# A change to a kernel

A Trainium2 kernel in Tile for eight cores. Each change is traced through the code before it is run; then its result is given, and at the end why.

## The inputs

From the reference program:

~~~python
D_MODEL = 1024
BATCH = 1
SEQ = 1024
DEPTH = 1
NSA_HEADS = 8
NSA_KV_GROUPS = 2
NSA_HEAD_DIM = 64
NSA_REP = NSA_HEADS // NSA_KV_GROUPS
NSA_BRANCHES = 3
CMP_STRIDE = 16
CMP_BLOCK = 2 * CMP_STRIDE
CMP_HIDDEN = 2 * NSA_HEAD_DIM
SLC_BLOCK = 64
SLC_TOPK = 8
WINDOW = 512
Q_BLOCK = 128
RET_HEADS = 4
RET_HEAD_DIM = 128
RET_CHUNK = 128
N_BRANCH = 2
BRANCH_WIDTH = NSA_HEADS * NSA_HEAD_DIM
D_FF = -(-8 * D_MODEL // (3 * 256)) * 256
EPS = 1e-6
NEG_INF = -1e9
FORCE_BONUS = 1e4
Q_W = NSA_HEADS * NSA_HEAD_DIM
KV_W = NSA_BRANCHES * 2 * NSA_KV_GROUPS * NSA_HEAD_DIM
NSA_GATE_W = NSA_HEADS * NSA_BRANCHES
RET_W = 4 * RET_HEADS * RET_HEAD_DIM
MERGE_W = N_BRANCH * D_MODEL
N_IN = Q_W + KV_W + NSA_GATE_W + RET_W + MERGE_W
kernel_name = 'hybrid_nsa_retention_block'
_drawn_inputs = setup_float32
def setup_float32(seed: int = 0) -> dict:
    key = jax.random.key(0)
    ks = jax.random.split(key, 16)
    f32 = jnp.float32
    def nrm(k, shape, scale):
        return jax.random.normal(k, shape, f32) * scale
    def gain(k, shape):
        return 1.0 + 0.01 * jax.random.normal(k, shape, f32)
    L, dh = DEPTH, NSA_HEAD_DIM
    return {
        'x': jax.random.normal(ks[0], (BATCH, SEQ, D_MODEL), f32),
        'norm1_g': gain(ks[1], (L, D_MODEL)),
        'w_in': nrm(ks[2], (L, D_MODEL, N_IN), D_MODEL ** -0.5),
        'nsa_q_norm': gain(ks[3], (L, dh)),
        'nsa_k_norm': gain(ks[4], (L, NSA_BRANCHES, dh)),
        'cmp_pe': nrm(ks[5], (L, 2, CMP_BLOCK, dh), 0.1),
        'cmp_w1': nrm(ks[6], (L, 2, CMP_BLOCK, dh, CMP_HIDDEN), (CMP_BLOCK * dh) ** -0.5),
        'cmp_w2': nrm(ks[7], (L, 2, CMP_HIDDEN, dh), CMP_HIDDEN ** -0.5),
        'ret_gn_g': gain(ks[8], (L, RET_HEADS, RET_HEAD_DIM)),
        'w_branch': nrm(ks[9], (L, N_BRANCH, BRANCH_WIDTH, D_MODEL), BRANCH_WIDTH ** -0.5),
        'w_out': nrm(ks[10], (L, D_MODEL, D_MODEL), D_MODEL ** -0.5),
        'norm2_g': gain(ks[11], (L, D_MODEL)),
        'ffn_w_gate': nrm(ks[12], (L, D_MODEL, D_FF), D_MODEL ** -0.5),
        'ffn_w_up': nrm(ks[13], (L, D_MODEL, D_FF), D_MODEL ** -0.5),
        'ffn_w_down': nrm(ks[14], (L, D_FF, D_MODEL), D_FF ** -0.5),
    }
def setup_float32(seed=0):
    import zlib
    import numpy as np
    out = dict(_drawn_inputs(seed))
    spreads = {}
    factors = {'norm1_g': 6.837,
     'nsa_q_norm': 8.0,
     'nsa_k_norm': 8.0,
     'cmp_pe': 3.299,
     'ret_gn_g': 8.0,
     'norm2_g': 8.0}
    for name, (base, spread) in spreads.items():
        noise = np.random.default_rng([zlib.crc32(name.encode()), seed]).standard_normal(out[name].shape)
        drawn = base * np.exp(spread * noise) if base else spread * noise
        out[name] = jnp.asarray(drawn.astype(out[name].dtype))
    for name, factor in factors.items():
        out[name] = (out[name] * factor).astype(out[name].dtype)
    return out
def setup_inputs():
    return {k: jnp.asarray(v).astype(jnp.bfloat16) for k, v in setup_float32(0).items()}
~~~

## The kernel

This version passes the check below. Parts that the changes do not touch are left out, as marked.

~~~python
import numpy as np
import ml_dtypes
import concourse.bass as bass
from concourse import mybir
BF = mybir.dt.bfloat16
F32 = mybir.dt.float32
AF = mybir.ActivationFunctionType
OP = mybir.AluOpType
AX = mybir.AxisListType
NEG = -1e9
EPS = 1e-6
def input_shard_spec():
    return {"x": (None, ("core_a", "core_b", "hbm"), None)}
def _tables():
# ... lines 15 to 18 left out
    for pid in range(8):
        g, j, r = pid // 4, pid % 4, pid // 2
        gam = 1.0 - 2.0 ** (-5.0 - r)
        F = [np.stack([np.full(128, gam ** 128.0), (h2 == 0) * 1.0, (h2 == 1) * 1.0], 1)]
# ... lines 23 to 47 left out
        A = np.zeros((128, 4, 2, 32))
# ... lines 49 to 67 left out
def kernel(tc, ins, outs):
    from contextlib import ExitStack
    nc = tc.nc
    V, S, G, T = nc.vector, nc.scalar, nc.gpsimd, nc.tensor
# ... lines 72 to 86 left out
    with es:
        cst = es.enter_context(tc.sbuf_pool(name="cst", bufs=1, side="left"))
        per = es.enter_context(tc.sbuf_pool(name="per", bufs=1, side="right", reuse_waits="tile"))
        ps = es.enter_context(tc.psum_pool(name="ps", bufs=1))
        S.preload_act_table_set("natural_log_exp_and_others")
        ld = nc.sync.dma_start
        stream = []
        Sync = mybir.DependencyInfo(mybir.DependencyClass.Sync, mybir.DependencyReason.DATA)
        gate = []
        def sdma(out, in_):
            ins_ = ld(out=out, in_=in_)
            if gate:
                tc.add_manual_dep(ins_.ins, gate.pop().ins.name, Sync, reason="send first")
            if len(stream) >= 3:
                tc.add_manual_dep(ins_.ins, stream[-3].ins.name, Sync, reason="pace")
            stream.append(ins_)
# ... lines 103 to 106 left out
        rings = [(per, "w8", 9)]
        def w8(shape):
            p_, tag, n = rings[-1]
            return p_.tile(shape, BF, name=tag, tag=tag, bufs=n)
        def bank(tag="S"):
            return ps.tile([128, 512], F32, name=tag, tag=tag, bufs=2)
        def bankb(tag="tr"):
            return ps.tile([128, 1024], BF, name=tag, tag=tag, bufs=1)
        def bank1(tag="acc"):
            return ps.tile([128, 512], F32, name=tag, tag=tag, bufs=1)
        rab = cst.tile([128, 8, 32], F32, name="rab")
        rq = cst.tile([128, 8, 256], BF, name="rq")
        KT = [cst.tile([96, 1024], BF, name=f"KT{b}") for b in range(2)]
        vaug = cst.tile([128, 8, 194], BF, name="vaug")
# ... lines 121 to 125 left out
        cc = es2.enter_context(tc.collective(replica_groups=groups, shared_outs=[rab[:], rq[:], KTr[0], KTr[1], vaug[:], rret[:], rr[:], ry[:]], sems=7))
        a2a = "R p S f -> S p R f"
# ... lines 128 to 130 left out
        at_ = attp.__enter__()
        early = tc.sbuf_pool(name="early", bufs=1, side="right")
        ep = early.__enter__()
        g1B = ep.tile([128, 1024], BF, name="g1B")
        sdma(g1B[:], ins["norm1_g"][0].partition_broadcast(128))
        cbp = cst.tile([128, NP], BF, name="cbp")
        ld(out=cbp[:], in_=cpd[:, :])
        def wcols(c0, n):
            t_ = w8([128, 8, n])
            if n > 256:
                wdma(t_[:], win[:, :, c0:c0 + n])
# ... lines 142 to 147 stand in the diff
        ld(out=gq[:, 0:1], in_=ins["nsa_q_norm"][0].rearrange("(d o) -> d o", o=1))
# ... lines 149 to 161 stand in the diff
            ld(out=KT[b][64:96, :], in_=kad[:, 0:1024])
        ld(out=KC[64:96, :], in_=kad[:, 1024:1088])
        ld(out=QT[1][64:96].rearrange("p a b c d -> p (a b c d)"), in_=qad[ds(pid, 1), :, :].rearrange("o p c -> p (o c)"))
        cb = at_.tile([128, NB], BF, name="cb")
        sdma(cb[:], cbd[ds(pid, 1), :, :].rearrange("o p c -> p (o c)"))
        w2 = at_.tile([128, 2, 64], BF, name="w2")
        ld(out=w2[:], in_=ins["cmp_w2"][0].rearrange("v f d -> f v d"))
        kdec = cst.tile([128, 4], F32, name="kdec")
        ld(out=kdec[:], in_=kdd[:, :])
        cf = at_.tile([128, NF], F32, name="cf")
        ld(out=cf[:], in_=cfd[ds(pid, 1), :, :].rearrange("o p c -> p (o c)"))
        gn = cst.tile([128, 4], BF, name="gn")
        ld(out=gn[:], in_=ins["ret_gn_g"][0].rearrange("r e -> e r"))
# ... lines 175 to 181 left out
        Ainit = cb[:, 1148:1212]
        rowok = cf[:, 195:199]
        fold = cf[:, 199:327]
        ident = cbp[:, 0:128]
# ... lines 186 to 192 left out
        vmt = ep.tile([128, 8, 194], BF, name="vm")
        vm = vmt[:, :, 0:130].rearrange("p s (b d) -> p s b d", b=2)
# ... lines 195 to 197 left out
        def rs_(t_):
            S.activation(t_, t_, AF.Ln, bias=eps[0:t_.shape[0], :])
            S.activation(t_, t_, AF.Exp, scale=-0.5)
# ... lines 201 to 205 left out
        hT = cst.tile([128, 8, 128], BF, name="hT")
# ... lines 207 to 214 left out
        def rowproj(w, n, tag="Z"):
            pt = bank(tag)
            for k in range(8):
                T.matmul(pt[:, 0:n], lhsT=hT[:, k], rhs=w[:, k, 0:n], start=(k == 0), stop=(k == 7))
            return pt
        def colproj(pt, w, c):
            for k in range(8):
                T.matmul(pt[:, c * 128:(c + 1) * 128], lhsT=w[:, k, c * 128:(c + 1) * 128], rhs=hT[:, k], start=(k == 0), stop=(k == 7))
        kg = cst.tile([64, 3], F32, name="kg")
# ... lines 224 to 229 stand in the diff
        qsm = ep.tile([128, 8], F32, name="qsm")
        qh = ep.tile([128, 8, 64], BF, name="qh")
        S.activation(qsq[:], pqv, AF.Square, scale=0.125)
        V.tensor_reduce(qsm[:], qsq[:], AX.X, OP.add)
        rs_(qsm[:])
        pkvb = rowproj(wkv, 512)
        for n in range(2):
            V.tensor_tensor(qh[:, n * 4:n * 4 + 4], pqv[:, n * 4:n * 4 + 4], qsm[:, n * 4:n * 4 + 4].unsqueeze(2).to_broadcast([128, 4, 64]), OP.mult)
        pkv = pkvb[:].rearrange("p (b v g d) -> p b v g d", b=2, v=2, g=2)
# ... lines 239 to 247 stand in the diff
                for h2 in range(2):
                    c = hp * 2 + h2
                    T.transpose(tqs[gg][0:64, c * 128:(c + 1) * 128], qh[:, gg * 4 + h2 * 2 + hp, :], ident)
        qmv = qm[:].rearrange("p (g a b) (h i) -> p g a b h i", g=2, a=2, h=4)
        for jl in range(2):
            for gg in (1, 0):
                src = tqs[gg][0:64, 0:512].rearrange("p (h b i) -> p h b i", h=4, b=2)
# ... lines 255 to 271 stand in the diff
                src = tks[b][0:64, gg * 128:(gg + 1) * 128].unsqueeze(1).to_broadcast([64, 4, 128])
                if b:
                    S.activation(km[:, b, gg * 4:(gg + 1) * 4, :], src, AF.Copy, scale=kg[:, b + 1:b + 2])
                else:
                    V.tensor_scalar(km[:, b, gg * 4:(gg + 1) * 4, :], src, kg[:, b + 1:b + 2], None, OP.mult)
        nk = 0
# ... lines 278 to 324 stand in the diff
            wdma(t_[:], ins["w_branch"][0, n].rearrange("(k p) d -> p k d", p=128))
            wbr.insert(0, t_)
        wo = []
        for n in range(2):
            t_ = w8([128, 4, 1024])
# ... lines 330 to 336 stand in the diff
            return 4 if b < 5 else 2
        fgu = []
        def load_gu(n):
            b, i = n // 2, n % 2
            W = len_(b) * 128
# ... lines 342 to 355 stand in the diff
                        S.copy(rmv[:, :, hf, 0, :], src)
# ... lines 357 to 381 stand in the diff
            S.activation(ze[:], zc[:], AF.Exp, scale=-1.0)
            S.activation(ze[:], ze[:], AF.Ln, bias=one[:])
            if n == 0:
                S.activation(ze[:], ze[:], AF.Exp, scale=-1.0)
                G.tensor_tensor(ze[:], zc[:], ze[:], OP.mult)
                G.tensor_tensor(sgr[:], ze[:].rearrange("p (r c) -> p r c", r=4), gn[:].unsqueeze(2).to_broadcast([128, 4, 128]), OP.mult)
            else:
                S.activation(gz[:, (n - 1) * 4:n * 4].rearrange("p a b -> p (a b)"), ze[:], AF.Exp, scale=-1.0)
        A = at_.tile([128, 2, 4, 2, 32], BF, name="A")
        gt = at_.tile([128, 4, 2, 3], F32, name="gt")
        gtv = gt[:].rearrange("p s a b -> p s (a b)")
        rqv = rq[:].rearrange("p (s b) f -> p s b f", b=2)[:, :, ds((pid // 2) % 2, 1), :]
        def qt_copy(b):
            V.tensor_copy(QT[b][0:64].rearrange("p s a b i -> p s (a b i)"), rqv[0:64].rearrange("p s o f -> p s (o f)"))
        for b in (1, 0):
            V.tensor_copy(A[:, b].rearrange("p s h c -> p s (h c)"), Ainit.unsqueeze(1).to_broadcast([128, 4, 64]))
        gav = vaug[:].rearrange("p (s b) f -> p s b f", b=2)[:, :, ds((pid // 2) % 2, 1), :]
# ... lines 399 to 404 stand in the diff
            sgv = tg[:, 0:48].rearrange("p (s h c) -> p s h c", s=4, h=2)
            V.tensor_scalar(gtv, sgv[:, :, 0, :], hm0, None, OP.mult)
            V.scalar_tensor_tensor(gtv, sgv[:, :, 1, :], hm1, gtv, OP.mult, OP.add)
        ovb = cbp[0:63, 128:144]
        ya = at_.tile([128, 4, 2, 64], F32, name="ya")
        VC = at_.tile([64, 64], BF, name="VC")
        cm = at_.tile([128, 8], F32, name="cm")
        ce = at_.tile([128, 504], F32, name="ce")
# ... lines 413 to 419 stand in the diff
            hid = at_.tile([128, 2, 63], F32, name="hid")
            hv = hid0[:].rearrange("p (v a) n -> p v a n", a=2)
            V.tensor_tensor(hid[:], hv[:, :, 0, 0:63], hv[:, :, 1, 1:64], OP.add)
            ge = at_.tile([128, 2, 63], F32, name="ge")
            V.tensor_tensor(ge[:], hid[:], hid[:], OP.mult)
            V.tensor_scalar(ge[:], ge[:], 0.044715, 1.0, OP.mult, OP.add)
            V.tensor_tensor(ge[:], ge[:], hid[:], OP.mult)
            V.tensor_scalar(ge[:], ge[:], -2.0 * 0.7978845608028654, 43.0, OP.mult, OP.min)
            cs_["hid"], cs_["ge"] = hid, ge
        def cmp1b():
            ge = cs_["ge"]
            S.activation(ge[:], ge[:], AF.Exp)
            S.activation(ge[:], ge[:], AF.Ln, bias=one[:])
            S.activation(ge[:], ge[:], AF.Exp, scale=-1.0)
        def cmp1c():
            hg = at_.tile([128, 2, 63], BF, name="hg")
            V.tensor_tensor(hg[:], cs_["hid"][:], cs_["ge"][:], OP.mult)
            pc = bank1()
            for kv in range(2):
                T.matmul(pc[0:63, kv * 64:(kv + 1) * 64], lhsT=hg[:, kv, :], rhs=w2[:, kv, :], start=True, stop=True)
            cs_["pc"] = pc
        def cmp2a():
            pc = cs_["pc"]
            kcs = at_.tile([64, 1], F32, name="kcs")
            kcj = at_.tile([64, 64], F32, name="kcj")
            S.activation(kcj[0:63, :], pc[0:63, 0:64], AF.Square, scale=0.125, accum_out=kcs[0:63, :])
            rs_(kcs[0:63, :])
            kch = at_.tile([64, 64], BF, name="kch")
            V.tensor_scalar(kch[0:63, :], pc[0:63, 0:64], kcs[0:63, :], None, OP.mult)
            V.tensor_copy(VC[0:63, :], pc[0:63, 64:128])
            cs_["kch"] = kch
        def cmp3():
            tkc = bankb()
            T.transpose(tkc[0:64, 0:63], cs_["kch"][0:63, :], ident[0:63, 0:63])
            V.tensor_scalar(KC[0:64, 0:63], tkc[0:64, 0:63], kg[:, 0:1], None, OP.mult)
        def cmp4a():
            pS = bank("T")
            for s in range(4):
                for hp in range(2):
                    c = (s * 2 + hp) * 63
                    T.matmul(pS[:, c:c + 63], lhsT=QT[1][0:66, s, hp], rhs=KC[0:66, 0:63], start=True, stop=False)
                    T.matmul(pS[:, c:c + 63], lhsT=ident, rhs=cmask[:, s], start=False, stop=True)
            pSv = pS[:, 0:504].rearrange("p (a n) -> p a n", a=8)
            V.tensor_reduce(cm[:], pSv, AX.X, OP.max)
            V.tensor_tensor(cev, pSv, cm[:].unsqueeze(2).to_broadcast([128, 8, 63]), OP.subtract)
        def cmp4b():
            S.activation(ce[:], ce[:], AF.Exp)
        def cmp4c():
            V.tensor_reduce(cm[:], cev, AX.X, OP.add)
            V.reciprocal(cm[:], cm[:])
            V.tensor_tensor(cm[:].rearrange("p (s h) -> p s h", s=4), cm[:].rearrange("p (s h) -> p s h", s=4), rowok.unsqueeze(2).to_broadcast([128, 4, 2]), OP.mult)
            cp = at_.tile([128, 8, 64], BF, name="cp")
            V.tensor_tensor(cp[:, :, 0:63], cev, cm[:].unsqueeze(2).to_broadcast([128, 8, 63]), OP.mult)
            cs_["cp"] = cp
        def cmp5():
            tPs = [bankb(), bank("Z")[:].bitcast(BF)]
            for n in range(2):
                for a in range(4):
                    T.transpose(tPs[n][0:63, a * 128:(a + 1) * 128], cs_["cp"][:, n * 4 + a, 0:63], ident)
            for n in range(2):
                (S.copy if n else V.tensor_copy)(PTc[0:63, 2 * n:2 * n + 2].rearrange("p a b c d -> p (a b c d)"), tPs[n][0:63, 0:512])
        def cmp6a():
            pI = bank("Z")
            for s in range(4):
                for hp in range(2):
                    T.matmul(pI[:, s * 16:(s + 1) * 16], lhsT=PTc[0:63, s, hp], rhs=ovb, start=(hp == 0), stop=(hp == 1))
# ... lines 486 to 492 stand in the diff
            irep = at_.tile([128, 4, 16], F32, name="irep")
            for s in range(4):
                V.max(out=t8[:, s], in_=imp[:, s])
            for s in range(4):
                V.match_replace(out=irep[:, s], in_to_replace=t8[:, s], in_values=imp[:, s], imm_value=-3e38)
            V.tensor_tensor(imp[:], imp[:], irep[:], OP.is_equal)
            V.tensor_scalar(A[:, 0, :, :, 3:19], imp[:].unsqueeze(2).to_broadcast([128, 4, 2, 16]), NEG, None, OP.mult)
# ... lines 500 to 508 left out
        def aug_write(b, s0, s1):
            tA = bankb()
            for s in range(s0, s1):
                for hp in range(2):
                    c = (s * 2 + hp) * 128
                    T.transpose(tA[64:96, c:c + 128], A[:, b, s, hp, :], ident)
            S.copy(QT[b][64:96, s0:s1].rearrange("p a b c d -> p (a b c d)"), tA[64:96, s0 * 256:s1 * 256])
        yT = cst.tile([128, 8, 128], BF, name="yT")
        pm = at_.tile([128, 2, 4, 2, 4], F32, name="pm")
        def kgroups(b, s):
            return list(range(0, s + 1)) if b == 0 else list(range(max(0, s - 2), s + 1))
        def mask_of(b, s, kq):
            return 0 if kq == s else (1 if (b == 1 and kq == s - 2) else None)
        def max_group(b, s, m):
            kq = kgroups(b, s)[m]
            K = 83 if b == 0 else 67
            pt = bank("S")
            mk = mask_of(b, s, kq)
            for hp in range(2):
                T.matmul(pt[:, hp * 256:(hp + 1) * 256], lhsT=QT[b][0:K, s, hp], rhs=KT[b][0:K, kq * 256:(kq + 1) * 256], start=True, stop=(mk is None))
                if mk is not None:
                    T.matmul(pt[:, hp * 256:(hp + 1) * 256], lhsT=ident, rhs=mrow[mk], start=False, stop=True)
# ... lines 531 to 537 stand in the diff
            K = 83 if b == 0 else 67
            if m == 0:
                PTs[b, s] = at_.tile([128, 4, 2, 256], BF, name="PT", tag="PT", bufs=3)
            pt = bank("T")
            mk = mask_of(b, s, kq)
            for kt in range(2):
                T.matmul(pt[:, kt * 256:(kt + 1) * 256], lhsT=KT[b][0:K, kq * 256 + kt * 128:kq * 256 + (kt + 1) * 128], rhs=QT[b][0:K, s], start=True, stop=(mk is None))
                if mk is not None:
                    T.matmul(pt[:, kt * 256:(kt + 1) * 256], lhsT=ident, rhs=mT[mk][:, kt, :].unsqueeze(1).to_broadcast([128, 4, 64]), start=False, stop=True)
            S.activation(PTs[b, s][:, m].rearrange("p a b -> p (a b)"), pt[:], AF.Exp)
        def att_pv(b, s):
# ... lines 549 to 551 left out
            for hp in range(2):
                for m, kq in enumerate(kgs):
                    for kt in range(2):
                        T.matmul(po[:, hp * 65:(hp + 1) * 65], lhsT=PT[:, m, kt, hp * 128:(hp + 1) * 128], rhs=vaug[:, kq * 2 + kt, b * 65:(b + 1) * 65],
                                 start=(m == 0 and kt == 0), stop=(m == len(kgs) - 1 and kt == 1))
            pov = po[:, 0:130].rearrange("p (h d) -> p h d", h=2)
            cd = at_.tile([128, 2], F32, name="cd", tag="cd", bufs=2)
            V.reciprocal(cd[:], pov[:, :, 64])
            V.tensor_tensor(cd[:], cd[:], gt[:, s, :, b + 1], OP.mult)
            if b == 1:
                V.tensor_tensor(ya[:, s], pov[:, :, 0:64], cd[:].unsqueeze(2).to_broadcast([128, 2, 64]), OP.mult)
# ... lines 563 to 580 stand in the diff
        st = at_.tile([128, 8, 128], F32, name="st")
        stb = at_.tile([128, 8, 128], BF, name="stb")
        qdT = at_.tile([128, 8, 128], BF, name="qdT")
        kr = at_.tile([128, 8, 128], BF, name="kr")
        def ret1():
            G.tensor_tensor(qdT[:], rv4[:, :, 0, :], qdB.unsqueeze(1).to_broadcast([128, 8, 128]), OP.mult)
            tk = bankb()
            for c in range(8):
                T.transpose(tk[:, c * 128:(c + 1) * 128], rv4[:, c, 1, :], ident)
            S.copy(kr[:].rearrange("p a b -> p (a b)"), tk[:])
        rst = []
        def ret2a():
            for n in range(2):
                pt = bank("Z")
                rst.append(pt)
                for c in range(n * 4, min(n * 4 + 4, 7)):
                    T.matmul(pt[:, (c % 4) * 128:(c % 4 + 1) * 128], lhsT=kr[:, c], rhs=rv4[:, c, 3, :], start=True, stop=True)
        def ret2b():
            for c in range(7):
                src = rst[c // 4][:, (c % 4) * 128:(c % 4 + 1) * 128]
                if c == 0:
                    V.tensor_copy(st[:, 1], src)
                else:
                    V.scalar_tensor_tensor(st[:, c + 1], st[:, c], gC, src, OP.mult, OP.add)
            G.tensor_copy(stb[:, 1:8], st[:, 1:8])
        ret_at = []
        def ret3(n):
            pt = bank("Z")
            for c in range(4):
                T.matmul(pt[:, c * 128:(c + 1) * 128], lhsT=rv4[:, n * 4 + c, 1, :], rhs=rv4[:, n * 4 + c, 0, :], start=True, stop=True)
            at = at_.tile([128, 4, 128], BF, name="at", tag="at", bufs=2)
            V.tensor_tensor(at[:], pt[:].rearrange("p (c i) -> p c i", c=4), DT.unsqueeze(1).to_broadcast([128, 4, 128]), OP.mult)
            ret_at.append(at)
        def ret4(n):
# ... lines 615 to 621 left out
            if n == 1:
                inc = cc.remote_dma_broadcast_einops(rr[:], oT[:], remote_sem=cc.sems[5], rearrange=a2a)
                cc.wait_inc(cc.sems[5], inc, acquire=[rr[:]])
        yr = cst.tile([128, 4, 128], BF, name="yr")
        yrf = yr[:].rearrange("p a b -> p (a b)")
        yc = cst.tile([128, 512], F32, name="yc")
        yR = cst.tile([128, 4, 128], BF, name="yR")
        def gn1():
            rv = rr[:].rearrange("p (r h) f -> p r h f", h=2)
            V.tensor_tensor(yr[:], rv[:, :, 0], rv[:, :, 1], OP.add)
# ... lines 632 to 640 stand in the diff
            S.activation(yrs[:], pv[:], AF.Ln, bias=eps[:])
            S.activation(yrs[:], yrs[:], AF.Exp, scale=-0.5)
            V.tensor_tensor(yc[:], yc[:], yrs[:], OP.mult)
            V.tensor_tensor(yR[:].rearrange("p a b -> p (a b)"), yc[:], sgr[:].rearrange("p a b -> p (a b)"), OP.mult)
        def free_early():
# ... lines 646 to 790 stand in the diff
            pt = bank("Z")
            for k in range(8):
                T.matmul(pt[:], lhsT=mx[:, k], rhs=wo[k // 4][:, k % 4, n * 512:(n + 1) * 512], start=(k == 0), stop=(k == 7))
            V.tensor_tensor(x2[:, n * 512:(n + 1) * 512], x_t[:, n * 512:(n + 1) * 512], pt[:], OP.add)
            junk = lp.tile([128, 512], BF, name="junk2", tag="junk2", bufs=1)
            S.activation(junk[:], x2[:, n * 512:(n + 1) * 512], AF.Square, scale=1.0 / 32, accum_out=x2s[:, n:n + 1])
        r2 = lp.tile([128, 1], F32, name="r2")
        V.tensor_tensor(r2[:], x2s[:, 0:1], x2s[:, 1:2], OP.add)
# ... lines 799 to 826 left out
        every = [per.tile([128, 8, 512], BF, name="w8", tag="w8", bufs=9) for n in range(2)]
        orr = outs[0][0].rearrange("(r p) d -> p r d", p=128)
        for n in range(2):
# ... lines 830 to 836 left out
            with tc.collective(replica_groups=groups, shared_outs=[every[n][:]], sems=1) as c2:
                (sem,) = c2.sems
                inc = c2.remote_dma_broadcast_einops(every[n][:], ot[:], remote_sem=sem, repeat="R p f -> S p R f")
                c2.wait_inc(sem, inc, acquire=[every[n][:]])
            for hf in range(2):
                nc.sync.dma_start(out=orr[:, hf * 4:(hf + 1) * 4, n * 512:(n + 1) * 512], in_=every[n][:, hf * 4:(hf + 1) * 4, :])
~~~

## The check

Each version is built for the chip and then run in the instruction-level simulator with its race detector on. The run must end, and the outputs must be finite and agree with the reference within bounds. A version can fail by a data race, a semaphore race, a deadlock, NaN or inf, wrong values, a read of memory that it has not written, or a refusal by the build. The simulator fills memory that was never written with NaN and refuses most reads of bytes that still belong to an earlier tile. Tile gives a tile its slot at its first write; tiles of one tag take their slots in the order in which the code first writes them, while other ready work may be reordered; a deadlock over slots is found when the kernel is built.

## Change 1, to the kernel above

~~~diff
--- before.py
+++ after.py
@@ -142,6 +142,13 @@
             else:
                 sdma(t_[:], win[:, :, c0:c0 + n])
             return t_
+        wc = wcols(512, 256)
+        pe = ep.tile([32, 2, 64], BF, name="pe")
+        ld(out=pe[:], in_=ins["cmp_pe"][0].rearrange("v l d -> l v d"))
+        w1 = w8([128, 32, 128])
+        for kv in range(2):
+            for lh in range(2):
+                sdma(w1[kv * 64:(kv + 1) * 64, lh * 16:(lh + 1) * 16], ins["cmp_w1"][0, kv].rearrange("l d f -> d l f")[:, lh * 16:(lh + 1) * 16])
         wq = wcols(0, 512)
         wkv = wcols(768, 512)
         gq = cst.tile([64, 4], BF, name="gq")
@@ -149,13 +156,6 @@
         ld(out=gq[:, 1:4], in_=ins["nsa_k_norm"][0].rearrange("b d -> d b"))
         wzg = ep.tile([128, 8, 24], BF, name="wzg")
         ld(out=wzg[:], in_=win[:, :, 1280:1304])
-        wc = wcols(512, 256)
-        pe = ep.tile([32, 2, 64], BF, name="pe")
-        ld(out=pe[:], in_=ins["cmp_pe"][0].rearrange("v l d -> l v d"))
-        w1 = w8([128, 32, 128])
-        for kv in range(2):
-            for lh in range(2):
-                sdma(w1[kv * 64:(kv + 1) * 64, lh * 16:(lh + 1) * 16], ins["cmp_w1"][0, kv].rearrange("l d f -> d l f")[:, lh * 16:(lh + 1) * 16])
         QT = [at_.tile([96, 4, 2, 2, 64], BF, name=f"QT{b}") for b in range(2)]
         KC = at_.tile([96, 64], BF, name="KC")
         for b in (1, 0):
@@ -224,6 +224,33 @@
         V.tensor_scalar(kg[:], gq[:, 1:4], 0.125, None, OP.mult)
         V.tensor_tensor(kg[:], kg[:], gq[:, 0:1].to_broadcast([64, 3]), OP.mult)
         wr = [wcols(1304, 512)]
+        cs_ = {}
+        pc_ = bank("Z")
+        for gg in range(2):
+            for kv in range(2):
+                for k in range(8):
+                    T.matmul(pc_[kv * 64:(kv + 1) * 64, gg * 128:(gg + 1) * 128], lhsT=wc[:, k, kv * 128 + gg * 64:kv * 128 + gg * 64 + 64], rhs=hT[:, k], start=(k == 0), stop=(k == 7))
+        tpe = bankb()
+        for kv in range(2):
+            T.transpose(tpe[kv * 64:(kv + 1) * 64, 0:32], pe[:, kv, :], ident[0:32, 0:32])
+        peT = ep.tile([128, 32], F32, name="peT")
+        V.tensor_copy(peT[:], tpe[:, 0:32])
+        kvp = ep.tile([128, 2, 16, 16], BF, name="kvp")
+        for part in range(2):
+            V.tensor_tensor(kvp[:, part], pc_[:, 0:256].rearrange("p (c l) -> p c l", l=16), peT[:, part * 16:(part + 1) * 16].unsqueeze(1).to_broadcast([128, 16, 16]), OP.add)
+        pts = [bank("T"), bank("T")]
+        for kv in range(2):
+            for part in range(2):
+                for l in range(16):
+                    c = part * 16
+                    T.matmul(pts[kv][:, c:c + 16], lhsT=w1[kv * 64:(kv + 1) * 64, part * 16 + l, :], rhs=kvp[kv * 64:(kv + 1) * 64, part, :, l], start=(l == 0), stop=(l == 15))
+        hab = ep.tile([128, 8, 4, 8], F32, name="hab")
+        for kv in range(2):
+            pv_ = pts[kv][:, 0:32].rearrange("p (a g c) -> p a g c", a=2, g=2)
+            for gg in range(2):
+                S.copy(hab[:, gg * 4:(gg + 1) * 4, kv * 2:kv * 2 + 2], pv_[:, :, gg, :].unsqueeze(1).to_broadcast([128, 4, 2, 8]))
+        n1 = cc.remote_dma_broadcast_einops(rab[:], hab[:].rearrange("p s a c -> p s (a c)"), remote_sem=cc.sems[3], rearrange=a2a)
+        cc.wait_inc(cc.sems[3], n1, acquire=[rab[:]])
         pq = rowproj(wq, 512)
         qsq = ep.tile([128, 8, 64], F32, name="qsq")
         pqv = pq[:].rearrange("p (h d) -> p h d", d=64)
@@ -239,9 +266,6 @@
         kh = ep.tile([128, 2, 2, 64], BF, name="kh")
         ksq = ep.tile([128, 2, 2, 64], F32, name="ksq")
         ksm = ep.tile([128, 2, 2], F32, name="ksm")
-        S.activation(ksq[:], pkv[:, :, 0], AF.Square, scale=0.125)
-        V.tensor_reduce(ksm[:], ksq[:], AX.X, OP.add)
-        rs_(ksm[:])
         tqs = [bank(t_)[:].bitcast(BF) for t_ in ("S", "S")]
         for gg in range(2):
             for hp in range(2):
@@ -255,17 +279,15 @@
                 (V.tensor_copy if gg else S.copy)(qmv[0:64, gg, :, jl], src[:, :, jl, :].unsqueeze(1).to_broadcast([64, 2, 4, 64]))
         n2 = cc.remote_dma_broadcast_einops(rq[0:64], qm[0:64], remote_sem=cc.sems[0], rearrange=a2a)
         cc.wait_inc(cc.sems[0], n2, acquire=[rq[0:64]])
-        pc_ = bank("Z")
-        for gg in range(2):
-            for kv in range(2):
-                for k in range(8):
-                    T.matmul(pc_[kv * 64:(kv + 1) * 64, gg * 128:(gg + 1) * 128], lhsT=wc[:, k, kv * 128 + gg * 64:kv * 128 + gg * 64 + 64], rhs=hT[:, k], start=(k == 0), stop=(k == 7))
+        S.activation(ksq[:], pkv[:, :, 0], AF.Square, scale=0.125)
+        V.tensor_reduce(ksm[:], ksq[:], AX.X, OP.add)
+        rs_(ksm[:])
         V.tensor_tensor(kh[:], pkv[:, :, 0], ksm[:].unsqueeze(3).to_broadcast([128, 2, 2, 64]), OP.mult)
         tks = [bank("T")[:].bitcast(BF) for b in range(2)]
+        pzg = rowproj(wzg, 24, "S")
         for gg in range(2):
             for b in (1, 0):
                 T.transpose(tks[b][0:64, gg * 128:(gg + 1) * 128], kh[:, b, gg, :], ident)
-        pzg = rowproj(wzg, 24, "S")
         km = ep.tile([64, 2, 8, 128], BF, name="km")
         for gg in range(2):
             for b in (1, 0):
@@ -278,47 +300,29 @@
         for b in (1, 0):
             nk += cc.remote_dma_broadcast_einops(KTr[b], km[:, b], remote_sem=cc.sems[1], rearrange=a2a)
         cc.wait_inc(cc.sems[1], nk, acquire=[KTr[0], KTr[1]])
-        sg = ep.tile([128, 24], F32, name="sg")
-        V.tensor_scalar(sg[:], pzg[:, 0:24], -1.0, 80.0, OP.mult, OP.min)
-        S.activation(sg[:], sg[:], AF.Exp)
-        tpe = bankb()
-        for kv in range(2):
-            T.transpose(tpe[kv * 64:(kv + 1) * 64, 0:32], pe[:, kv, :], ident[0:32, 0:32])
-        peT = ep.tile([128, 32], F32, name="peT")
-        V.tensor_copy(peT[:], tpe[:, 0:32])
-        V.tensor_scalar(sg[:], sg[:], 1.0, None, OP.add)
-        sgb = ep.tile([128, 24], BF, name="sgb")
-        with nc.allow_low_precision("gates"):
-            V.reciprocal(sgb[:], sg[:])
-        tg = bankb()
-        for gg in range(2):
-            T.transpose(tg[64:76, gg * 128:(gg + 1) * 128], sgb[:, gg * 12:(gg + 1) * 12], ident)
-        kvp = ep.tile([128, 2, 16, 16], BF, name="kvp")
-        for part in range(2):
-            V.tensor_tensor(kvp[:, part], pc_[:, 0:256].rearrange("p (c l) -> p c l", l=16), peT[:, part * 16:(part + 1) * 16].unsqueeze(1).to_broadcast([128, 16, 16]), OP.add)
-        for gg in range(2):
-            S.copy(vm[:, gg * 4:(gg + 1) * 4, :, 0:64], pkv[:, :, 1, gg, :].unsqueeze(1).to_broadcast([128, 4, 2, 64]))
-        vmv = vmt[:].rearrange("p (g a b) f -> p g a b f", g=2, a=2)
-        for gg in range(2):
-            V.tensor_copy(vmv[64:76, gg, :, :, 130:194], tg[64:76, gg * 128:gg * 128 + 128].rearrange("p (b i) -> p b i", b=2).unsqueeze(1).to_broadcast([12, 2, 2, 64]))
-        nv = cc.remote_dma_broadcast_einops(vaug[:], vmt[:], remote_sem=cc.sems[2], rearrange=a2a)
-        cc.wait_inc(cc.sems[2], nv, acquire=[vaug[:]])
-        pts = [bank("T"), bank("S")]
-        for kv in range(2):
-            for part in range(2):
-                for l in range(16):
-                    c = part * 16
-                    T.matmul(pts[kv][:, c:c + 16], lhsT=w1[kv * 64:(kv + 1) * 64, part * 16 + l, :], rhs=kvp[kv * 64:(kv + 1) * 64, part, :, l], start=(l == 0), stop=(l == 15))
-        hab = ep.tile([128, 8, 4, 8], F32, name="hab")
-        for kv in range(2):
-            pv_ = pts[kv][:, 0:32].rearrange("p (a g c) -> p a g c", a=2, g=2)
+        def vsend_a():
+            sg = ep.tile([128, 24], F32, name="sg")
+            V.tensor_scalar(sg[:], pzg[:, 0:24], -1.0, 80.0, OP.mult, OP.min)
+            S.activation(sg[:], sg[:], AF.Exp)
+            cs_["sg"] = sg
             for gg in range(2):
-                S.copy(hab[:, gg * 4:(gg + 1) * 4, kv * 2:kv * 2 + 2], pv_[:, :, gg, :].unsqueeze(1).to_broadcast([128, 4, 2, 8]))
-        n1 = cc.remote_dma_broadcast_einops(rab[:], hab[:].rearrange("p s a c -> p s (a c)"), remote_sem=cc.sems[3], rearrange=a2a)
-        cc.wait_inc(cc.sems[3], n1, acquire=[rab[:]])
-        gate.append(cc.last_trigger)
+                S.copy(vm[:, gg * 4:(gg + 1) * 4, :, 0:64], pkv[:, :, 1, gg, :].unsqueeze(1).to_broadcast([128, 4, 2, 64]))
+        def vsend_b():
+            sg = cs_["sg"]
+            V.tensor_scalar(sg[:], sg[:], 1.0, None, OP.add)
+            sgb = ep.tile([128, 24], BF, name="sgb")
+            with nc.allow_low_precision("gates"):
+                V.reciprocal(sgb[:], sg[:])
+            tg = bankb()
+            for gg in range(2):
+                T.transpose(tg[64:76, gg * 128:(gg + 1) * 128], sgb[:, gg * 12:(gg + 1) * 12], ident)
+            vmv = vmt[:].rearrange("p (g a b) f -> p g a b f", g=2, a=2)
+            for gg in range(2):
+                V.tensor_copy(vmv[64:76, gg, :, :, 130:194], tg[64:76, gg * 128:gg * 128 + 128].rearrange("p (b i) -> p b i", b=2).unsqueeze(1).to_broadcast([12, 2, 2, 64]))
+            nv = cc.remote_dma_broadcast_einops(vaug[:], vmt[:], remote_sem=cc.sems[2], rearrange=a2a)
+            cc.wait_inc(cc.sems[2], nv, acquire=[vaug[:]])
         wr += [wcols(1304 + n * 512, 512) for n in (1, 2)]
-        zw = [wcols(2840 + n * 512, 512) for n in range(5)]
+        zw = {n: wcols(2840 + n * 512, 512) for n in (0, 3, 4, 1, 2)}
         wbr = []
         for n in (1, 0):
             t_ = w8([128, 4, 1024])
@@ -330,7 +334,7 @@
             wdma(t_[:], ins["w_out"][0].rearrange("(k p) d -> p k d", p=128)[:, n * 4:(n + 1) * 4, :])
             wo.append(t_)
         g2B = cst.tile([128, 1024], BF, name="g2B")
-        ld(out=g2B[:], in_=ins["norm2_g"][0].partition_broadcast(128))
+        sdma(g2B[:], ins["norm2_g"][0].partition_broadcast(128))
         ffd = [ins["ffn_w_gate"][0].rearrange("(k p) n -> p k n", p=128), ins["ffn_w_up"][0].rearrange("(k p) n -> p k n", p=128),
                ins["ffn_w_down"][0].rearrange("(k p) n -> p k n", p=128)]
         def len_(b):
@@ -342,14 +346,16 @@
             t_ = w8([128, 8, 512])
             wdma(t_[:, :, 0:W], ffd[i][:, :, b * 512:b * 512 + W])
             fgu.append(t_)
-        for n in range(6):
-            load_gu(n)
         rmv = rm[:].rearrange("p (r h) a c -> p r h a c", h=2)
-        def ret_proj(n):
+        rps = {}
+        def ret_q(n, c):
+            if c == 0:
+                rps[n] = bank("Z")
+            pt = rps[n]
             if n < 2:
-                pt = bank("Z")
-                for c in range(4):
-                    colproj(pt, wr[n], c)
+                colproj(pt, wr[n], c)
+                if c < 3:
+                    return
                 src = pt[:].rearrange("p (r c) -> p r c", r=4)
                 for hf in range(2):
                     if n == 0:
@@ -357,25 +363,31 @@
                     else:
                         S.mul(rmv[:, :, hf, 1, :], src, 128.0 ** -0.5)
             else:
-                pt = rowproj(wr[2], 512)
+                for k in (2 * c, 2 * c + 1):
+                    T.matmul(pt[:], lhsT=hT[:, k], rhs=wr[2][:, k, :], start=(k == 0), stop=(k == 7))
+                if c < 3:
+                    return
                 src = pt[:].rearrange("p (r h c) -> p r h c", r=4, h=2)
                 for hf in range(2):
-                    cs_ = slice(hf * 64, (hf + 1) * 64)
-                    S.copy(rmv[:, :, hf, 2, cs_], src[:, :, hf, :])
+                    sl = slice(hf * 64, (hf + 1) * 64)
+                    S.copy(rmv[:, :, hf, 2, sl], src[:, :, hf, :])
                 for hf in range(2):
-                    cs_ = slice(hf * 64, (hf + 1) * 64)
-                    V.tensor_tensor(rmv[:, :, hf, 3, cs_], src[:, :, hf, :], kdec[:].unsqueeze(2).to_broadcast([128, 4, 64]), OP.mult)
+                    sl = slice(hf * 64, (hf + 1) * 64)
+                    V.tensor_tensor(rmv[:, :, hf, 3, sl], src[:, :, hf, :], kdec[:].unsqueeze(2).to_broadcast([128, 4, 64]), OP.mult)
                 inc = cc.remote_dma_broadcast_einops(rret[:], rm[:].rearrange("p s a c -> p s (a c)"), remote_sem=cc.sems[4], rearrange=a2a)
                 cc.wait_inc(cc.sems[4], inc, acquire=[rret[:]])
+                free_early()
         gz = cst.tile([128, 16, 128], BF, name="gz")
         sgr = cst.tile([128, 4, 128], F32, name="sgr")
         zcs = {}
-        def zm_a(n):
-            pt = bank("Z")
-            for c in range(4):
-                colproj(pt, zw[n], c)
-            zcs[n] = zc = at_.tile([128, 512], F32, name="zc", tag="zc", bufs=2)
-            V.tensor_scalar(zc[:], pt[:], -43.0, None, OP.max)
+        def zm_q(n, c):
+            if c == 0:
+                zcs["p", n] = bank("Z")
+            pt = zcs["p", n]
+            colproj(pt, zw[n], c)
+            if c == 3:
+                zcs[n] = zc = at_.tile([128, 512], F32, name="zc", tag="zc", bufs=2)
+                V.tensor_scalar(zc[:], pt[:], -43.0, None, OP.max)
         def zm_b(n):
             zc = zcs[n]
             ze = at_.tile([128, 512], F32, name="ze", tag="ze", bufs=1)
@@ -399,6 +411,9 @@
         def gates():
             sgD = at_.tile([128, 4, 2, 64], BF, name="sgD")
             V.tensor_copy(sgD[64:76], gav[64:76, :, :, 130:194].to_broadcast([12, 4, 2, 64]))
+            cs_["sgD"] = sgD
+        def gates_b():
+            sgD = cs_["sgD"]
             tg = bankb()
             for s in range(4):
                 T.transpose(tg[:, s * 12:(s + 1) * 12], sgD[64:76, s].rearrange("p a i -> p (a i)"), ident[64:76, 64:76])
@@ -413,7 +428,6 @@
         cev = ce[:].rearrange("p (a n) -> p a n", a=8)
         PTc = at_.tile([64, 4, 2, 2, 64], BF, name="PTc")
         imp = at_.tile([128, 4, 16], F32, name="imp")
-        cs_ = {}
         def cmp1a():
             hid0 = at_.tile([128, 4, 64], F32, name="hid0")
             V.tensor_copy(hid0[:].rearrange("p a (r c) -> p a r c", r=8), rab[:].rearrange("p r (a c) -> p a r c", a=4))
@@ -486,7 +500,9 @@
             i1 = at_.tile([128, 64], F32, name="i1")
             V.tensor_copy(i1[:], pI[:, 0:64])
             cs_["pI"] = pI
-            T.matmul(pI[:, 64:128], lhsT=fold, rhs=i1[:], start=True, stop=True)
+            cs_["i1"] = i1
+        def cmp6c():
+            T.matmul(cs_["pI"][:, 64:128], lhsT=fold, rhs=cs_["i1"][:], start=True, stop=True)
         def cmp6b():
             V.tensor_tensor(imp[:], cs_["pI"][:, 64:128].rearrange("p (s j) -> p s j", s=4), bonus, OP.add)
             t8 = at_.tile([128, 4, 8], F32, name="t8")
@@ -531,7 +547,6 @@
             V.tensor_reduce(pm[:, b, s, :, m], pt[:].rearrange("p (h k) -> p h k", h=2), AX.X, OP.max)
         def att_aug(b, s):
             V.tensor_reduce(A[:, b, s, :, 2], pm[:, b, s, :, 0:len(kgroups(b, s))], AX.X, OP.max, negate=True)
-            aug_write(b, s, s + 1)
         PTs = {}
         def exp_group(b, s, m):
             kq = kgroups(b, s)[m]
@@ -563,18 +578,13 @@
             else:
                 for hp in range(2):
                     V.scalar_tensor_tensor(ya[:, s, hp], pov[:, hp, 0:64], cd[:, hp:hp + 1], ya[:, s, hp], OP.mult, OP.add)
-        def zipped(a, b):
-            na, nb = (len(kgroups(*a)) if a else 0), (len(kgroups(*b)) if b else 0)
-            for m in range(max(na, nb)):
-                if m < na:
-                    max_group(*a, m)
-                if m < nb:
-                    exp_group(*b, m)
-        def att_fin(s):
-            yb = at_.tile([128, 128], BF, name="yb", tag="yb", bufs=2)
-            V.tensor_copy(yb[:], ya[:, s].rearrange("p h d -> p (h d)"))
+        ybs = {}
+        def att_fin1(s):
+            ybs[s] = at_.tile([128, 128], BF, name="yb", tag="yb", bufs=2)
+            V.tensor_copy(ybs[s][:], ya[:, s].rearrange("p h d -> p (h d)"))
+        def att_fin2(s):
             ty = bankb()
-            T.transpose(ty[:, 0:128], yb[:], ident)
+            T.transpose(ty[:, 0:128], ybs[s][:], ident)
             V.tensor_copy(yT[:, 2 * s:2 * s + 2, :], ty[:, 0:128].unsqueeze(1).to_broadcast([128, 2, 128]))
         rv4 = rret[:].rearrange("p r (a c) -> p r a c", a=4)
         oT = cst.tile([128, 8, 128], BF, name="oT")
@@ -632,9 +642,10 @@
             pmu = bank("Z")
             T.matmul(pmu[:], lhsT=oned[:], rhs=yrf, start=True, stop=True)
             V.tensor_tensor(yc[:], yrf, pmu[:], OP.subtract)
-        def gn2():
-            ysq = at_.tile([128, 512], BF, name="ysq")
+        ysq = cst.tile([128, 512], BF, name="ysq")
+        def gn2a():
             S.activation(ysq[:], yc[:], AF.Square)
+        def gn2b():
             pv = bank("Z")
             T.matmul(pv[:], lhsT=oned[:], rhs=ysq[:], start=True, stop=True)
             yrs = at_.tile([128, 512], F32, name="yrs")
@@ -646,145 +657,214 @@
             early.__exit__(None, None, None)
             er = es.enter_context(tc.sbuf_pool(name="er", bufs=1, side="right", reuse_waits="tile"))
             rings.append((er, "w8b", 3))
-            for n in range(6, 9):
+            for n in range(3):
                 load_gu(n)
+            rings.pop()
+            for n in range(3, 8):
+                load_gu(n)
+        tbd = [yc[:], sgr[:].rearrange("p a b -> p (a b)")]
+        ups = {}
+        def u_q(br, n, c, out, mul=None):
+            if c == 0:
+                ups[br, n] = bank("S" if br else "T")
+            u = ups[br, n]
+            dc = n * 4 + c
+            for k in range(4):
+                rhs = yNv[0][:, k // 2, :, k % 2, :] if br == 0 else yR[:, k]
+                T.matmul(u[:, c * 128:(c + 1) * 128], lhsT=wbr[br][:, k, dc * 128:(dc + 1) * 128], rhs=rhs, start=(k == 0), stop=(k == 3))
+            if c == 3:
+                V.tensor_tensor(out, u[:], gz[:, br * 8 + n * 4:br * 8 + n * 4 + 4].rearrange("p a b -> p (a b)"), OP.mult)
+        yNv = []
+        fill = []
+        def add(fn, *a):
+            fill.append((fn, a))
+        for n in range(3):
+            for c4 in range(4):
+                add(ret_q, n, c4)
+        def zmf(n, prev):
+            for c4 in range(4):
+                if c4 == 1 and prev is not None:
+                    add(lambda n_, c_, p_: (zm_q(n_, c_), zm_b(p_)), n, c4, prev)
+                else:
+                    add(zm_q, n, c4)
+        zmf(0, None)
+        zmf(3, 0)
+        add(ret1)
+        add(zm_q, 4, 0)
+        add(lambda: (ret2a(), zm_b(3)))
+        add(lambda: (zm_q(4, 1), ret2b()))
+        add(zm_q, 4, 2)
+        add(zm_q, 4, 3)
+        add(ret3, 0)
+        add(ret3, 1)
+        add(lambda: (zm_q(1, 0), zm_b(4)))
+        add(ret4, 0)
+        add(ret4, 1)
+        for c4 in range(1, 4):
+            add(zm_q, 1, c4)
+        add(zm_q, 2, 0)
+        add(lambda: (zm_q(2, 1), zm_b(1)))
+        add(gn1)
+        add(zm_q, 2, 2)
+        add(lambda: (gn2a(), zm_q(2, 3)))
+        add(gn2b)
+        add(zm_b, 2)
+        def f(n=1):
+            for _ in range(n):
+                if fill:
+                    fn, a = fill.pop(0)
+                    fn(*a)
         w, c = 1, 0
-        M, E, P, Au, F = max_group, exp_group, att_pv, att_aug, att_fin
-        V.tensor_copy(A[:, 1].rearrange("p s h c -> p s (h c)"), Ainit.unsqueeze(1).to_broadcast([128, 4, 64]))
+        M, E, P, A1, F1, F2 = max_group, exp_group, att_pv, att_aug, att_fin1, att_fin2
+        def A2(b, s):
+            aug_write(b, s, s + 1)
+        f(2)
+        cmp1a()
+        vsend_a()
+        f(2)
+        vsend_b()
+        cmp1b()
+        cmp1c()
         qt_copy(1)
         M(w, 0, 0)
+        cmp2a()
         M(w, 1, 0)
+        cmp3()
         M(w, 1, 1)
-        Au(w, 0)
+        cmp4a()
+        A1(w, 0)
+        A2(w, 0)
         gates()
+        f(2)
+        gates_b()
         M(w, 2, 0)
-        cmp1a()
-        cmp1b()
+        cmp4b()
         E(w, 0, 0)
+        qt_copy(0)
+        f(1)
+        cmp4c()
+        A1(w, 1)
         M(w, 2, 1)
-        Au(w, 1)
-        cmp1c()
+        A2(w, 1)
+        f(1)
+        cmp5()
+        E(w, 1, 0)
+        cmp6a()
         M(w, 2, 2)
-        cmp2a()
-        E(w, 1, 0)
+        cmp6c()
         E(w, 1, 1)
-        cmp3()
-        Au(w, 2)
+        cmp6b()
         P(w, 0)
-        cmp4a()
-        ret_proj(0)
+        f(1)
+        aug_write(0, 3, 4)
+        A1(w, 2)
+        f(1)
+        A2(w, 2)
+        M(c, 3, 0)
+        E(w, 2, 0)
+        aug_write(0, 0, 3)
+        M(c, 3, 1)
+        E(w, 2, 1)
+        M(c, 3, 2)
+        E(w, 2, 2)
+        M(c, 3, 3)
+        P(w, 1)
+        f(1)
+        A1(c, 3)
         M(w, 3, 0)
-        cmp4b()
-        E(w, 2, 0)
-        qt_copy(0)
-        V.tensor_copy(A[:, 0].rearrange("p s h c -> p s (h c)"), Ainit.unsqueeze(1).to_broadcast([128, 4, 64]))
-        cmp4c()
-        E(w, 2, 1)
+        A2(c, 3)
+        f(1)
         M(w, 3, 1)
-        E(w, 2, 2)
-        cmp5()
+        E(c, 3, 0)
+        f(1)
         M(w, 3, 2)
-        ret_proj(1)
-        cmp6a()
-        Au(w, 3)
-        P(w, 1)
-        cmp6b()
+        E(c, 3, 1)
+        P(w, 2)
+        f(1)
+        A1(w, 3)
+        E(c, 3, 2)
+        A2(w, 3)
+        M(c, 2, 0)
+        E(c, 3, 3)
+        f(1)
+        M(c, 2, 1)
         E(w, 3, 0)
+        f(1)
+        M(c, 2, 2)
         E(w, 3, 1)
-        ret_proj(2)
-        free_early()
-        P(w, 2)
-        aug_write(0, 3, 4)
+        f(1)
+        A1(c, 2)
         E(w, 3, 2)
-        for m in range(4):
-            M(c, 3, m)
-        zm_a(0)
+        A2(c, 2)
+        f(1)
+        M(c, 1, 0)
         P(w, 3)
         cmp7()
-        aug_write(0, 0, 3)
-        Au(c, 3)
-        zm_b(0)
-        for m in range(3):
-            M(c, 2, m)
-            E(c, 3, m)
-        zm_a(1)
-        E(c, 3, 3)
-        Au(c, 2)
-        zm_b(1)
-        ret1()
-        P(c, 3)
-        M(c, 1, 0)
         E(c, 2, 0)
+        f(1)
         M(c, 1, 1)
         E(c, 2, 1)
-        ret2a()
+        f(1)
+        P(c, 3)
+        A1(c, 1)
+        F1(3)
         E(c, 2, 2)
-        Au(c, 1)
-        ret2b()
+        A2(c, 1)
+        f(1)
         M(c, 0, 0)
-        ret3(0)
+        F2(3)
         E(c, 1, 0)
+        f(1)
         P(c, 2)
+        A1(c, 0)
+        F1(2)
         E(c, 1, 1)
-        ret3(1)
-        Au(c, 0)
-        F(3)
-        ret4(0)
+        A2(c, 0)
+        f(1)
+        F2(2)
+        f(1)
+        P(c, 1)
         E(c, 0, 0)
-        ret4(1)
-        P(c, 1)
-        F(2)
-        zm_a(2)
+        F1(1)
+        f(1)
+        F2(1)
         P(c, 0)
-        F(1)
-        F(0)
+        F1(0)
+        f(1)
+        F2(0)
         inc = cc.remote_dma_broadcast_einops(ry[:], yT[:], remote_sem=cc.sems[6], rearrange=a2a)
         cc.wait_inc(cc.sems[6], inc, acquire=[ry[:]])
-        zm_b(2)
-        zm_a(3)
-        gn1()
-        zm_a(4)
-        zm_b(3)
-        gn2()
-        zm_b(4)
+        while fill:
+            f()
+        for n in range(2):
+            for c4 in range(4):
+                u_q(1, n, c4, tbd[n])
+        load_gu(8)
+        load_gu(9)
         attp.__exit__(None, None, None)
         lp = es.enter_context(tc.sbuf_pool(name="late", bufs=1, side="left", reuse_waits="tile"))
-        rings.append((lp, "w8c", 4))
         fdn = []
         def load_dn(b):
             t_ = w8([128, 4, 1024]) if b < 5 else lp.tile([128, 2, 1024], BF, name="fd5")
             wdma(t_[:, 0:len_(b)], ffd[2][:, b * 4:b * 4 + len_(b), :])
             fdn.append(t_)
-        for b in range(2):
+        load_gu(10)
+        load_gu(11)
+        rings.append((lp, "w8c", 4))
+        for b in range(4):
             load_dn(b)
-        rings.append(rings[0])
-        for n in range(6 + 3, 12):
-            load_gu(n)
         rings.pop()
-        load_dn(2)
-        load_dn(3)
-        rings.append(rings[0])
         load_dn(4)
-        rings.pop()
         load_dn(5)
         mx = lp.tile([128, 8, 128], BF, name="mx")
-        def branch(br, n):
-            u = bank("S" if br else "T")
-            for c in range(4):
-                dc = n * 4 + c
-                for k in range(4):
-                    rhs = yNv[:, k // 2, :, k % 2, :] if br == 0 else yR[:, k]
-                    T.matmul(u[:, c * 128:(c + 1) * 128], lhsT=wbr[br][:, k, dc * 128:(dc + 1) * 128], rhs=rhs, start=(k == 0), stop=(k == 3))
-            o = lp.tile([128, 512], F32, name="tb", tag="tb", bufs=3)
-            V.tensor_tensor(o[:], u[:], gz[:, br * 8 + n * 4:br * 8 + n * 4 + 4].rearrange("p a b -> p (a b)"), OP.mult)
-            return o
-        tb = [branch(1, n) for n in range(2)]
         yN1 = lp.tile([128, 2, 256], BF, name="yN1")
         V.tensor_copy(yN1[:], ry[:].rearrange("p (g a b) f -> p g a (b f)", g=2, a=2)[:, :, ds(pid % 2, 1), :].rearrange("p g o f -> p g (o f)"))
-        yNv = yN1[:].rearrange("p g (s h i) -> p g s h i", s=2, h=2)
+        yNv.append(yN1[:].rearrange("p g (s h i) -> p g s h i", s=2, h=2))
         for n in range(2):
-            ta = branch(0, n)
-            V.tensor_tensor(mx[:, n * 4:n * 4 + 4].rearrange("p a b -> p (a b)"), ta[:], tb[n][:], OP.add)
+            ta = lp.tile([128, 512], F32, name="ta", tag="ta", bufs=2)
+            for c4 in range(4):
+                u_q(0, n, c4, ta[:])
+            V.tensor_tensor(mx[:, n * 4:n * 4 + 4].rearrange("p a b -> p (a b)"), ta[:], tbd[n], OP.add)
         x2 = lp.tile([128, 1024], F32, name="x2")
         x2s = lp.tile([128, 2], F32, name="x2s")
         for n in range(2):
~~~

### Trace

1. Hunks in diff order.
   - `wc`, `pe` and `w1` load before `wq` and `wkv`. Tag `w8` (9 slots).
   - The compressed-KV chain (`pc_`, `tpe`, `kvp`, `pts`, `hab`, send on `sems[3]`) moves before `pq`. `pts` changes from T,S to T,T.
   - The `ksq` chain moves after the q send, and `pzg` before the k transposes.
   - Gates and v send become `vsend_a`/`vsend_b` (`sems[2]`). `gate.append` goes, and `zw` becomes a dict loaded as 0,3,4,1,2.
   - `g2B` goes through `sdma`, and the six early `load_gu` calls go.
   - `ret_proj` and `zm_a` become quarters (tag Z). `free_early` moves into `ret_q(2,3)`.
   - `gates`, `cmp6`, `att_aug`, `att_fin` and `gn2` are split. `ysq` moves to `cst`.
   - The schedule is rewritten with a `fill` list. The branch-1 products go to `yc` and `sgr`, and load order changes.

2. Who writes the inputs of the moved chain? `hT` and `ident` are set up above it, `wc`, `pe` and `w1` have their loads, and `cs_ = {}` precedes every use. The old local `cs_` slice is renamed `sl`, so the dictionary is not shadowed. `kvp` is written whole by `for part in range(2)`; `hab` is filled by gg 0,1 × kv 0,1: [8,4,8] complete before the send.

3. Z ring (2 banks), first part. Order: `pc_`, `pq`, `pkvb`, then `rps[0]`. `pkvb` stays live until `vsend_a` copies `pkv[:, :, 1, gg, :]`. `rps[0]` is first written by the opening `f(2)`, earlier in code. It needs one bank: `pq` ends with the `qh` multiplies, so it is free. Then `f(2)` closes `rps[0]` with the copies at c=3. No third bank is demanded.

4. S and T rings. S: two `tqs`, then `pzg` after the `qm` copies release one. `pzg` ends at `V.tensor_scalar(sg[:], pzg[:, 0:24], ...)` in `vsend_a`, ahead of the first `M`. T: two `pts` end with the `hab` copies, then two `tks` end with `km`. `cmp4a` reads `pS` in the same function. `acc`: `pc` from `cmp1c` ends in `cmp2a`, with no `P` between them. `tr`: each printed user reads its bank out before the next one.

5. Fill trips by hand. `f(2)`, `f(2)`: ret_q(0,0..3). After `gates()`: ret_q(1,0), (1,1). Then single calls give (1,2) and (1,3) before `cmp5()`. So `cmp5`'s Z bank and `pI` meet no open projection. ret_q(2,0) follows `cmp6b`, and (2,3) follows `A2(c, 3)`. For n=2 the k pairs are 0-1, 2-3, 4-5, 6-7, one group per bank with start at k=0 only. Other matmuls in between go to other banks, so no `first_mm` clears it.

6. Does `ret2a` deadlock? `add(zm_q, 4, 0)` leaves one Z bank open until zm_q(4,3), and `ret2a` wants two more: three tiles for two banks. The second `rst` bank must wait. `rst[0]` is read by `ret2b` for c=0..3, and those reads need only matmuls c=0..3 into `rst[0]` and the `st` chain. They do not need `rst[1]`. zm_q(4,1..3) likewise write an already held bank. Other ready work may pass the blocked first write, so either release can arrive: `src = rst[c // 4]...` shows no cycle. Tightest PSUM place, but it resolves.

7. Other nestings: `gn1` opens `pmu` beside zm_q(2,1)'s bank, two in all; `gn2b` comes after zm_q(2,3). `ret4`'s bank lines are left out.

8. Early pool lifetime. Does `free_early` precede a use of `ep`? `vsend_b` is called after four fills and `free_early` runs in the twelfth. The `rm` send precedes it on the lines just above. No printed later use of an `ep` tile remains.

9. `w8` order: wc, w1, wq, wkv, wr0, wr1, wr2, z0, z3 fill nine. Then z4, z1, z2, wbr1, wbr0, wo0, wo1 replace wc through wr2. gu0-2 go to `er` (3). gu3..gu7 replace z0, z3, z4, z1, z2, the order of consumption in `fill`. gu8 replaces wbr1 (used before the late pool), gu9 wbr0, gu10 wo0, gu11 wo1. dn0-3 take the four `w8c` slots and dn4 follows gu3. Every replaced tile is consumed without needing its replacement, and `sdma` pacing points only backward in the same order. `rings` returns to `per` after each pop. The bodies of `wdma` and the FFN are left out; `fgu` keeps indices 0..11 in order.

10. `gate` removal: `if gate:` is now false. That edge, "send first", held back one load behind a trigger. The data edges come from the tiles and the slot releases, and `wait_inc` with `acquire` still guards the received tensors. Each of sems 0-6 keeps one stream; `nk` still sums two sends.

11. Attention order. `A` is still initialised by `for b in (1, 0): V.tensor_copy(A[:, b]...)`, so the removed repeats lose nothing. `QT[1]` rows 64-95 come from the `qad` load, rows 0-63 from `qt_copy(1)`, both before `M(w,0,0)` and `cmp4a`. `QT[0]` gets `qt_copy(0)`, `aug_write(0,3,4)` after `cmp6b`, then `M(c,3,*)`; `aug_write(0,0,3)` precedes `M(c,2,0)`.
   - Counts: w has 1,2,3,3 groups and c has 1,2,3,4; every M comes before its A1, A2 and E, and every E before P.
   - PT has 3 slots: at most two tiles are live (w0,w1; w1,w2; w2,c3; c3,w3; c3,c2; c2,c1; c1,c0).
   - `gates_b` writes `gt` before `P(w, 0)`. `P(w,s)` writes `ya` before `P(c,s)` adds, and F1 follows each P(c,s).

12. Gates and the reused buffers. zm order 0,3,4,1,2 fills `gz` 8..15 then 0..7; all are drained by `while fill` before `u_q(1, ...)`. `yc` becomes `tbd[0]` and `sgr` becomes `tbd[1]`: their last readers are in `gn2b` (the `yR` product), and the matmuls feeding the new writes need `yR`. So the overwrite is ordered by data. `add(lambda ...)` takes `n_, c_, p_` as arguments, so no late binding.

13. Space: `ysq` adds 512 × 2 = 1024 B to `cst` and removes it from `at_`. The late pool swaps three 2 KiB `tb` slots for two `ta`, a net reduction. Moved PSUM operands stay on PE, DVE and ACT; none puts PSUM under GpSimd.

14. Weighing: the riskiest new access is the second `rst` bank against an open zm_q(4) bank, closed by `src = rst[c // 4][...]`, whose first four reads free a bank independently. Next is reuse of `sgr`, closed by the `yR` dependence. No certain fault was found, so the forecast is that the version will pass; the residual risk lies in left-out lines.

Verdict before the run: it passes the check (chance of passing: 83 in 100).

### Result

The version deadlocked.

~~~text
concourse.bass_interp.DeadlockException: Deadlock detected!
Tile Z_1145 (needed by I-1146, InstMatmult from kernel.py::607) is waiting for a slot of tag 'Z' (without tag= or offset=, a tile's tag is its name) of pool 'ps' (bufs=2); all of that tag's slots are held by Z_1100, Z_1140.
Tile w8_820 (needed by I-821, InstDMACopy from kernel.py::97) is waiting for a slot of tag 'w8' (without tag= or offset=, a tile's tag is its name) of pool 'per' (bufs=9); all of that tag's slots are held by w8_409, w8_412, w8_415, w8_418, w8_421, w8_424, w8_427, w8_814, w8_817.
If the tiles on a line above must be live at the same time, raise bufs= for their tag or give some of them another tag.
Core 0, ins I-824, InstDMACopy from kernel.py::97 deadlocked waiting for instruction I-821, InstDMACopy from kernel.py::97 to start in instruction I-824
Core 0, ins I-825, InstDMACopy from kernel.py::97 deadlocked waiting for instruction I-821, InstDMACopy from kernel.py::97 to complete in instruction I-825
Core 0, ins I-1147, InstMatmult from kernel.py::607 deadlocked waiting for instruction I-1146, InstMatmult from kernel.py::607 to start in instruction I-1147
Core 0, ins I-1148, InstMatmult from kernel.py::607 deadlocked waiting for instruction I-1147, InstMatmult from kernel.py::607 to start in instruction I-1148
Core 0, ins I-1154, InstMatmult from kernel.py::587 deadlocked waiting for instruction I-1148, InstMatmult from kernel.py::607 to start in instruction I-1154
Core 0, ins I-1155, InstTensorCopy from kernel.py::588 deadlocked waiting for instruction I-1154, InstMatmult from concourse/ke
~~~

## Trying a fix

The message's `Z_1145` is `rst[1]`: `I-1146` to `I-1148` are `ret2a`'s three matmuls for c=4..6. `Z_1100` is the open `zm_q(4, 0)` bank and `Z_1140` is `rst[0]`. `I-1154`/`I-1155` are `F2(2)`'s transpose and copy. That transpose stands behind `I-1148` on TensorE; the copy stands ahead of `ret2b`'s reads on VectorE, and those reads free `rst[0]`. `zm_q(4, 1..3)` also follow `I-1148`. `w8_820`, by load order gu5, waits for `w8_409`, `zw[4]`, so it is a consequence. The message is cut after `I-1155`. The change's `add(zm_q, 4, 0)` before `ret2a` set it off. A repair must keep both Z banks free for `ret2a` until `ret2b`; reordering this fill stretch needs no PSUM. Other printed nestings hold two banks; `ret4`'s likely does too.

~~~diff
--- before.py
+++ after.py
@@ -691,7 +691,7 @@
         zmf(3, 0)
         add(ret1)
-        add(zm_q, 4, 0)
         add(lambda: (ret2a(), zm_b(3)))
-        add(lambda: (zm_q(4, 1), ret2b()))
+        add(lambda: (ret2b(), zm_q(4, 0)))
+        add(zm_q, 4, 1)
         add(zm_q, 4, 2)
         add(zm_q, 4, 3)
~~~

`zm_q(3, 3)` has read out its bank before `ret2a`, so `rst` takes both Z slots. No Z tile is requested until `ret2b`, whose reads precede `zm_q(4, 0)`; `zw[4]` then frees gu5's slot. The number of fill entries and the space totals stay the same. The remaining risks are `ret4`'s left-out bank lines beside the open `zm_q(1, 0)` bank, and a fault in the late loads or buffer reuse that this deadlock hid. Passing is more likely than not. Chance of passing: 77 in 100.

The patched version passed the check.

The run confirms that the reordered fill entries end the deadlock and that nothing else fails the check; the patched version was not run on a chip. The patch cures the fault and gives up `zm_q(4, 0)` ahead of `ret2a`. "A repair must keep both Z banks free" is too strong: leaving `zm_q(4, 0)` open and calling `ret2b` directly after `ret2a` is another place to mend, untested. The patch moves more than the open bank: `ret2a` becomes the 22nd fill item and `ret2b` part of the 23rd, so `ret2b` now comes before `F2(2)`. `P(c, 2)` and `E(c, 1, 1)` stand between them instead, and the first has VectorE reads that wait for tensor work behind `ret2a`, so the free second Z bank still matters. The one run does not test the two moves apart. The word on `ret4`'s bank guesses at left-out lines.

## Why change 1 failed

A tile over the ring's count can be written only after a release, and on an engine whose order is fixed as written, as by `tc.manual_schedule`, the releasing read also waits for what stands before it on its own engine. The message shows the later tensor instructions held behind the blocked one; that the reads in `ret2b` stay behind the `yT` copy is inferred from the code order and agrees with the passing run. Before the change, `zm_a` opened, filled and read its bank in one call, so no projection bank was open at `ret2a`.

On a chip. The build stops while the instructions are being ordered, so no program exists and nothing reaches a chip.

The trace in hindsight. Step 6 found the right place and closed it wrongly. It counted "three tiles for two banks", then claimed that "Other ready work may pass the blocked first write, so either release can arrive". It looked only at the data inputs of the `rst[0]` reads, and it let the matmuls of `zm_q(4, 1..3)` pass the blocked write.

It did not look at the schedule there: `A2(c, 0)`, `f(1)`, `F2(2)`, `f(1)`, where `F2(2)` stands between the two fill items. Counting fills on past the twelfth makes `ret2a` the 23rd item and `ret2b` part of the 24th; step 5 stopped at the twelfth. Step 14 repeated the false closure.

Step 9 held for the w8 ring taken alone, but its consumers include `zm_q(4, 1..3)`, which the Z cycle stops. Step 11 lists "c1,c0" as live together. `P(c, 1)` precedes `E(c, 0, 0)` in the code, so the order does not require both, and the bound of two still stands.

To carry over. When a change keeps a PSUM tile open across interleaved work, count live tiles per tag at each first write. If the count exceeds `bufs`, follow the releasing reads through what they depend on and, where their engine's order is fixed as written (as by `tc.manual_schedule`), through everything written before them on their engine, including copies that wait for tensor work behind the blocked write.
